# A change to a kernel

A Trainium2 kernel in Tile. Each change is traced through the code before it is run; then its result is given, and at the end why.

## The reference

~~~python
import jax, jax.numpy as jnp
from jax import lax
import numpy as np
D_MODEL = 2048
BATCH = 1
SEQ = 256
DEPTH = 1
FOX_HEADS = 8
FOX_HD = 128
FOX_WIDTH = FOX_HEADS * FOX_HD
Q_BLOCK = 128
MLSTM_HEADS = 4
MLSTM_DQK = 128
MLSTM_DV = 256
MLSTM_QK_WIDTH = MLSTM_HEADS * MLSTM_DQK
MLSTM_V_WIDTH = MLSTM_HEADS * MLSTM_DV
MLSTM_CHUNK = 64
D_FF = 5632
CONV_W = 3
EPS = 1e-6
OFF_FQ = 0
OFF_FK = OFF_FQ + FOX_WIDTH
OFF_FV = OFF_FK + FOX_WIDTH
OFF_FF = OFF_FV + FOX_WIDTH
OFF_MQ = OFF_FF + FOX_HEADS
OFF_MK = OFF_MQ + MLSTM_QK_WIDTH
OFF_MV = OFF_MK + MLSTM_QK_WIDTH
OFF_MO = OFF_MV + MLSTM_V_WIDTH
OFF_MI = OFF_MO + MLSTM_V_WIDTH
OFF_MF = OFF_MI + MLSTM_HEADS
OFF_GA = OFF_MF + MLSTM_HEADS
OFF_GM = OFF_GA + D_MODEL
D_IN = OFF_GM + D_MODEL
kernel_name = "hybrid_fox_mlstm_convffn"
def rmsnorm(x, g):
    x32 = x.astype(jnp.float32)
    y = x32 * lax.rsqrt(jnp.mean(x32 * x32, axis=-1, keepdims=True) + EPS)
    return (y * g.astype(jnp.float32)).astype(x.dtype)
def forgetting_attention(q, k, v, log_f):
    B, S, H, D = q.shape
    F = jnp.cumsum(log_f, axis=1).transpose(0, 2, 1)
    scale = D ** -0.5
    outs = []
    for blk in range(S // Q_BLOCK):
        q0, q1 = blk * Q_BLOCK, (blk + 1) * Q_BLOCK
        qb = q[:, q0:q1].astype(jnp.float32)
        kb = k[:, :q1].astype(jnp.float32)
        vb = v[:, :q1]
        logits = jnp.einsum('bqhd,bkhd->bhqk', qb, kb) * scale
        logits = logits + F[:, :, q0:q1, None] - F[:, :, None, :q1]
        q_pos = q0 + jnp.arange(Q_BLOCK)
        k_pos = jnp.arange(q1)
        causal = k_pos[None, :] <= q_pos[:, None]
        logits = jnp.where(causal, logits, -jnp.inf)
        p = jax.nn.softmax(logits, axis=-1)
        outs.append(jnp.einsum('bhqk,bkhd->bqhd', p.astype(vb.dtype), vb))
    return jnp.concatenate(outs, axis=1)
def mlstm_chunkwise(q, k, v, i_pre, log_f):
    B, S, H, DK = q.shape
    DV = v.shape[-1]
    L = MLSTM_CHUNK
    NC = S // L
    f32 = jnp.float32
    def chunks(a):
        return a.astype(f32).reshape(B, NC, L, H, a.shape[-1]).transpose(1, 0, 3, 2, 4)
    def gchunks(a):
        return a.astype(f32).reshape(B, NC, L, H).transpose(1, 0, 3, 2)
    qc = chunks(q) * (DK ** -0.5)
    kc, vc = chunks(k), chunks(v)
    ic, fc = gchunks(i_pre), gchunks(log_f)
    causal = jnp.tril(jnp.ones((L, L), dtype=bool))
    def step(carry, inp):
        C, n, m = carry
        qt, kt, vt, it, ft = inp
        b = jnp.cumsum(ft, axis=-1)
        dlog = b[..., :, None] - b[..., None, :] + it[..., None, :]
        dlog = jnp.where(causal, dlog, -jnp.inf)
        inter = b + m[..., None]
        m_row = jnp.maximum(inter, dlog.max(axis=-1))
        s = jnp.einsum('bhtd,bhsd->bhts', qt, kt) * jnp.exp(dlog - m_row[..., None])
        inter_w = jnp.exp(inter - m_row)
        num = inter_w[..., None] * jnp.einsum('bhtd,bhde->bhte', qt, C) + jnp.einsum('bhts,bhse->bhte', s, vt)
        den = inter_w * jnp.einsum('bhtd,bhd->bht', qt, n) + s.sum(axis=-1)
        h = num / jnp.maximum(jnp.abs(den), jnp.exp(-m_row))[..., None]
        bL = b[..., -1]
        w_log = bL[..., None] - b + it
        m_new = jnp.maximum(bL + m, w_log.max(axis=-1))
        decay = jnp.exp(bL + m - m_new)
        ws = jnp.exp(w_log - m_new[..., None])
        C_new = decay[..., None, None] * C + jnp.einsum('bhs,bhsd,bhse->bhde', ws, kt, vt)
        n_new = decay[..., None] * n + jnp.einsum('bhs,bhsd->bhd', ws, kt)
        return (C_new, n_new, m_new), h
    init = (jnp.zeros((B, H, DK, DV), f32), jnp.zeros((B, H, DK), f32), jnp.zeros((B, H), f32))
    _, hs = lax.scan(step, init, (qc, kc, vc, ic, fc))
    return hs.transpose(1, 0, 3, 2, 4).reshape(B, S, H, DV).astype(v.dtype)
def causal_dwconv(u, w, b):
    S = u.shape[1]
    up = jnp.pad(u, ((0, 0), (CONV_W - 1, 0), (0, 0)))
    out = b
    for j in range(CONV_W):
        out = out + up[:, j:j + S] * w[j]
    return out
def setup_inputs(seed: int = 0) -> dict:
    key = jax.random.key(seed)
    ks = jax.random.split(key, 20)
    nrm = lambda k, shape, s: jax.random.normal(k, shape, jnp.float32) * s
    L = DEPTH
    return {
        "x": nrm(ks[0], (BATCH, SEQ, D_MODEL), 1.0),
        "norm1_g": 1.0 + nrm(ks[1], (L, D_MODEL), 0.1),
        "w_in": nrm(ks[2], (L, D_MODEL, D_IN), D_MODEL ** -0.5),
        "fox_f_bias": jnp.linspace(1.0, 4.0, FOX_HEADS, dtype=jnp.float32)[None] + nrm(ks[3], (L, FOX_HEADS), 0.1),
        "q_norm_g": 1.0 + nrm(ks[4], (L, FOX_HD), 0.1),
        "k_norm_g": 1.0 + nrm(ks[5], (L, FOX_HD), 0.1),
        "m_i_bias": nrm(ks[6], (L, MLSTM_HEADS), 0.1),
        "m_f_bias": jnp.linspace(3.0, 6.0, MLSTM_HEADS, dtype=jnp.float32)[None] + nrm(ks[7], (L, MLSTM_HEADS), 0.1),
        "m_norm_g": 1.0 + nrm(ks[8], (L, MLSTM_HEADS, MLSTM_DV), 0.1),
        "w_proj_a": nrm(ks[9], (L, FOX_WIDTH, D_MODEL), FOX_WIDTH ** -0.5),
        "w_proj_m": nrm(ks[10], (L, MLSTM_V_WIDTH, D_MODEL), MLSTM_V_WIDTH ** -0.5),
        "w_out": nrm(ks[11], (L, D_MODEL, D_MODEL), D_MODEL ** -0.5),
        "norm2_g": 1.0 + nrm(ks[12], (L, D_MODEL), 0.1),
        "w_up": nrm(ks[13], (L, D_MODEL, 2 * D_FF), D_MODEL ** -0.5),
        "conv_w": nrm(ks[14], (L, CONV_W, 2 * D_FF), CONV_W ** -0.5),
        "conv_b": nrm(ks[15], (L, 2 * D_FF), 0.02),
        "w_down": nrm(ks[16], (L, D_FF, D_MODEL), D_FF ** -0.5),
    }
def reference(x, norm1_g, w_in, fox_f_bias, q_norm_g, k_norm_g, m_i_bias, m_f_bias,
              m_norm_g, w_proj_a, w_proj_m, w_out, norm2_g, w_up, conv_w, conv_b, w_down):
    B, S, _ = x.shape
    for l in range(DEPTH):
        h = rmsnorm(x, norm1_g[l])
        z = jnp.einsum('bsd,de->bse', h, w_in[l])
        fq = rmsnorm(z[..., OFF_FQ:OFF_FK].reshape(B, S, FOX_HEADS, FOX_HD), q_norm_g[l])
        fk = rmsnorm(z[..., OFF_FK:OFF_FV].reshape(B, S, FOX_HEADS, FOX_HD), k_norm_g[l])
        fv = z[..., OFF_FV:OFF_FF].reshape(B, S, FOX_HEADS, FOX_HD)
        f_logf = jax.nn.log_sigmoid((z[..., OFF_FF:OFF_MQ] + fox_f_bias[l]).astype(jnp.float32))
        a_out = forgetting_attention(fq, fk, fv, f_logf).reshape(B, S, FOX_WIDTH)
        mq = z[..., OFF_MQ:OFF_MK].reshape(B, S, MLSTM_HEADS, MLSTM_DQK)
        mk = z[..., OFF_MK:OFF_MV].reshape(B, S, MLSTM_HEADS, MLSTM_DQK)
        mv = z[..., OFF_MV:OFF_MO].reshape(B, S, MLSTM_HEADS, MLSTM_DV)
        m_o = jax.nn.sigmoid(z[..., OFF_MO:OFF_MI]).reshape(B, S, MLSTM_HEADS, MLSTM_DV)
        m_ipre = (z[..., OFF_MI:OFF_MF] + m_i_bias[l]).astype(jnp.float32)
        m_logf = jax.nn.log_sigmoid((z[..., OFF_MF:OFF_GA] + m_f_bias[l]).astype(jnp.float32))
        hm = mlstm_chunkwise(mq, mk, mv, m_ipre, m_logf)
        m_out = (rmsnorm(hm, m_norm_g[l]) * m_o).reshape(B, S, MLSTM_V_WIDTH)
        g_a = jax.nn.sigmoid(z[..., OFF_GA:OFF_GM])
        g_m = jax.nn.sigmoid(z[..., OFF_GM:D_IN])
        merged = (g_a * jnp.einsum('bse,ed->bsd', a_out, w_proj_a[l])
                  + g_m * jnp.einsum('bse,ed->bsd', m_out, w_proj_m[l]))
        x = x + jnp.einsum('bsd,de->bse', merged, w_out[l])
        h2 = rmsnorm(x, norm2_g[l])
        u = causal_dwconv(jnp.einsum('bsd,df->bsf', h2, w_up[l]), conv_w[l], conv_b[l])
        u_gate, u_val = u[..., :D_FF], u[..., D_FF:]
        x = x + jnp.einsum('bsf,fd->bsd', jax.nn.silu(u_gate) * u_val, w_down[l])
    return x
_drawn_inputs = setup_inputs
def setup_inputs(seed=0):
    import zlib
    import numpy as np
    out = dict(_drawn_inputs(seed))
    spreads = {}
    factors = {'q_norm_g': 3.284, 'k_norm_g': 2.945, 'm_i_bias': 200.0, 'conv_b': 4.05}
    for name, (base, spread) in spreads.items():
        noise = np.random.default_rng([zlib.crc32(name.encode()), seed]).standard_normal(out[name].shape)
        drawn = base * np.exp(spread * noise) if base else spread * noise
        out[name] = __import__('jax').numpy.asarray(drawn.astype(out[name].dtype))
    for name, factor in factors.items():
        out[name] = (out[name] * factor).astype(out[name].dtype)
    return out
~~~

## The kernel

This version passes the check below. Parts that the changes do not touch are left out, as marked.

~~~python
from contextlib import ExitStack
import numpy as np
import concourse.bass as bass
import concourse.tile as tile
from concourse import mybir
from concourse._compat import with_exitstack
from concourse.masks import make_causal_mask, make_identity, make_upper_triangular
F32 = mybir.dt.float32
F32R = mybir.dt.float32r
BF16 = mybir.dt.bfloat16
AF = mybir.ActivationFunctionType
ALU = mybir.AluOpType
AX = mybir.AxisListType
P = 128
D = 2048
S = 256
KD = D // P
FH, FD = 8, 128
MH, MDK, MDV = 4, 128, 256
FOXW = FH * FD
MW = MH * MDV
DFF = 5632
NF = DFF // P
EPS = 1e-6
BIG = 1e30
NG = 16
MOG = (348, 346, 346)
PLAIN = "p" * 8
G_PAIRS = "pSpSpSpp"
WO_PAIRS = "pSpSpSpp"
Y_PAIRS = "p" + "SZpSZSp" * 2 + "SZpSZpp"
N_S = len(Y_PAIRS) - Y_PAIRS.count("p")
C_G1, C_G2, C_QG, C_KG, C_MG, C_CONV = 0, 16, 32, 33, 34, 42
CST = C_CONV + 2 * NF * 4
class Lazy:
    def __init__(self, f):
        self.f = f
    def __getitem__(self, i):
        return self.f(i)
@with_exitstack
def trunk(ctx: ExitStack, tc: tile.TileContext, a):
    nc = tc.nc
    const = ctx.enter_context(tc.tile_pool(name="const", bufs=1))
    wpool = ctx.enter_context(tc.tile_pool(name="wpool", bufs=3))
    big = ctx.enter_context(tc.tile_pool(name="big", bufs=1))
    work = ctx.enter_context(tc.tile_pool(name="work", bufs=2))
    dram = ctx.enter_context(tc.tile_pool(name="dram", bufs=1, space=bass.MemoryType.DRAM))
    psacc = ctx.enter_context(tc.tile_pool(name="psacc", bufs=4, space=bass.MemoryType.PSUM))
    psaux = ctx.enter_context(tc.tile_pool(name="psaux", bufs=4, space=bass.MemoryType.PSUM))
    def acc_tile(name):
        return psacc.tile([P, 512], F32, tag="acc", name=name)
    def aux_tile(name):
        return psaux.tile([P, 512], F32, tag="aux", name=name)
    def a8(name, shape, dtype=F32):
        return big.tile([P, *shape], dtype, tag="a8", bufs=14, name=name)
    def scratch(name, shape, tag="w2k", bufs=4):
        return work.tile(shape, F32, tag=tag, bufs=bufs, name=name)
    def junk_tile(n):
        return work.tile([P, 512], BF16, tag="junk", bufs=1, name="junk")[:, :n]
    def small(name, shape, bufs=4):
        return work.tile(shape, F32, tag=f"s_{name}", bufs=bufs, name=name)
    chunks, subs_of = [], []
    def add_chunk(ap, n, pieces=None):
        at = 0
        for kind in pieces or (n // 2, n):
            own = isinstance(kind, str)
            subs_of.append((len(chunks), kind if own else "part", None if own else slice(at, kind)))
            at = at if own else kind
        chunks.append((ap, n, ap.tensor.name))
    def add_b(ap, n):
        for i in range(ap.shape[0]):
            add_chunk(ap[i], 4 * n)
# ... lines 73 to 75 left out
    z_sums = []
    def add_pairs(ap, patterns):
        for i, kind in enumerate("".join(patterns)):
            if kind == "Z":
                t = dram.tile([P, 2048], F32, name=f"t{len(z_sums)}")
                z_sums.append((t, ap[i]))
                add_chunk(ap[i][:, 512:], 1536, (1024, 1536))
                add_chunk(t, 2048)
            else:
                add_chunk(ap[i], 2048, ("b", "b21", "t13", "t24") if kind == "S" else None)
    def sums_in_dram(i):
        t, w = z_sums[i]
        q = lambda x, n: x[:, n * 512 : (n + 1) * 512]
        b12, b11, b22, b21 = (q(w, n) for n in range(4))
        put_to = lambda o, x: lambda: nc.gpsimd.dma_start(o, x)
        add_to = lambda o, x: lambda: nc.gpsimd.dma_start(o, x, accum_op=ALU.add)
        return [
            put_to(
                t[:, :1024].rearrange("p (i c) -> p i c", i=2),
                b12.unsqueeze(1).to_broadcast([P, 2, 512]),
            ),
            add_to(t[:, :1024], w[:, 512:1536]),
            put_to(q(t, 2), q(t, 0)), add_to(q(t, 2), b22),
            put_to(q(t, 3), q(t, 2)), add_to(q(t, 3), b21),
        ]
    for name in ("w_fox", "w_mqk", "w_mv"):
        add_b(a[name], 512)
    add_pairs(a["w_g"], [PLAIN] + [G_PAIRS] * 3)
    add_b(a["w_p"], 512)
    add_pairs(a["w_out"], [WO_PAIRS] * 2)
    n = len(subs_of)
    add_b(a["w_up"], 512)
    subs_of[n + 1], subs_of[n + 2] = subs_of[n + 2], subs_of[n + 1]
    add_pairs(a["w_dn"], [Y_PAIRS] * 2)
    raws, subs, s_tiles, last_of = {}, {}, {"of": None}, {}
    n_chunk = len(chunks)
    def load_chunk(i, part=None):
        if i >= n_chunk or (i in raws and part != 1):
            return
        src, n, _ = chunks[i]
        if i not in raws:
            raws[i] = wpool.tile([P, 2048], F32, tag="raw", bufs=3, name=f"raw{i}")
        c = slice(0, n) if part is None else slice(part * n // 2, (part + 1) * n // 2)
        nc.sync.dma_start(raws[i][:, c], src[:, c])
    def split_sub(j):
        if j >= len(subs_of) or j in subs:
            return
        i, kind, cols = subs_of[j]
        load_chunk(i)
        if j < KD:
            put(hT[j][:, 0, :], hT[j][:, 1, :], xT[j], cst[:, C_G1 + j : C_G1 + j + 1])
        n = 512 if kind == "b21" else cols.stop - cols.start if cols else chunks[i][1] // 2
        raw, sums = raws[i], s_tiles.get("sums")
        if kind == "part":
            src = raw[:, cols]
        elif kind == "b":
            src = raw[:, 512:1536]
            if s_tiles["of"] != chunks[i][2]:
                s_tiles["of"] = chunks[i][2]
                s_tiles["sums"] = a8(f"sums{i}", [2048])
            sums = s_tiles["sums"]
            with tc.issue_after(last_of["wl"].ins):
                nc.vector.tensor_tensor(
                    sums[:, :1024].rearrange("p (i c) -> p i c", i=2),
                    raw[:, :512].unsqueeze(1).to_broadcast([P, 2, 512]),
                    src.rearrange("p (i c) -> p i c", i=2), ALU.add,
                )
        elif kind == "b21":
            src = raw[:, 1536:]
            nc.vector.tensor_tensor(sums[:, 1024:1536], raw[:, 1024:1536], sums[:, :512], ALU.add)
        elif kind == "t13":
            src = sums[:, :1024]
            nc.vector.tensor_tensor(sums[:, 1536:], raw[:, 1536:], sums[:, 1024:1536], ALU.add)
        else:
            src = sums[:, 1024:]
        wh = wpool.tile([P, 1024], F32R, tag="wh", bufs=4, name=f"wh{j}")
        wl = wpool.tile([P, 1024], F32R, tag="wl", bufs=4, name=f"wl{j}")
        nc.scalar.activation(wh[:, :n], src, AF.Copy)
        last_of["wl"] = nc.vector.tensor_tensor(
            wl[:, :n], src, wh[:, :n].bitcast(F32), ALU.subtract
        )
        subs[j] = (wh[:, :n], wl[:, :n])
    state = {"sub": 0}
    def next_sub(ahead=2):
        j = state["sub"]
        state["sub"] = j + 1
        i = subs_of[j][0]
        for c in range(i, i + 3):
            load_chunk(c)
        for q in range(j, j + ahead):
            split_sub(q)
        return subs.pop(j)
    tasks = []
    def run_tasks(n):
        for _ in range(min(n, len(tasks))):
            tasks.pop(0)()
    def put(hi, lo, src, scale=None):
        if scale is None:
            nc.scalar.activation(hi, src, AF.Copy)
            return nc.vector.tensor_tensor(lo, src, hi.bitcast(F32), ALU.subtract)
        else:
            nc.scalar.activation(hi, src, AF.Copy, scale=scale)
            nc.vector.scalar_tensor_tensor(
                out=lo, in0=src, scalar=scale, in1=hi.bitcast(F32), op0=ALU.mult, op1=ALU.subtract
            )
    def operand(name, n=KD):
        ts = [a8(f"{name}{i}", [4, 2, S], F32R) for i in range((n + 3) // 4)]
        return [ts[k // 4][:, k % 4] for k in range(n)], [
            ts[m // 2][:, 2 * (m % 2) : 2 * (m % 2) + 2] for m in range(n // 2)
        ]
    def put_pair(pair, src):
        return put(pair[:, :, 0, :], pair[:, :, 1, :], src.rearrange("p (k s) -> p k s", k=2))
    def put_sums(src, dst, keep):
        a11, a21, a12, a22 = (src[:, i * P : (i + 1) * P] for i in range(4))
        n = 4 if keep else 3
        sv = scratch("sv", [P, n * P])
        s2, s3, s4 = (sv[:, i * P : (i + 1) * P] for i in range(3))
        s1 = sv[:, 3 * P :] if keep else a21
        nc.vector.tensor_tensor(s3, a11, a21, ALU.subtract)
        nc.vector.tensor_tensor(s1, a21, a22, ALU.subtract)
        nc.vector.tensor_tensor(s2, s1, a11, ALU.subtract)
        nc.vector.tensor_tensor(s4, a12, s2, ALU.add)
        put(dst[0], dst[1], sv)
    def mm(out, lhsT, rhs, start, stop):
        last_of["mm"] = nc.tensor.matmul(out, lhsT, rhs, start=start, stop=stop)
    def product_b(outs, act, k, wh, wl, first, last):
        for tok in range(2):
            t = slice(tok * P, (tok + 1) * P)
            for o, w in zip(outs[tok], wh):
                mm(o, act[k][:, 1, t], w, first, False)
            for o, w in zip(outs[tok], wh):
                mm(o, act[k][:, 0, t], w, False, False)
            for o, w in zip(outs[tok], wl):
                mm(o, act[k][:, 0, t], w, False, last)
    def block_b(name, act, n_k, n, k0=0, per_chunk=1, pool=acc_tile):
        outs = [[pool(f"{name}_{tok}")[:, :n]] for tok in range(2)]
        for k in range(0, n_k, 2):
            wh, wl = next_sub()
            for q in range(2):
                ws = slice(q * n, (q + 1) * n)
                product_b(
                    outs, act, k0 + k + q, [wh[:, ws]], [wl[:, ws]],
                    k + q == 0, k + q == n_k - 1,
                )
            if k % 4 == 2:
                run_tasks(per_chunk)
        return [o[0] for o in outs]
    def products_a(z, act, ks, wh, wl, first, last):
        for q in range(0, len(ks), 2):
            two = [(slice(i * P, (i + 1) * P), act[ks[i]]) for i in (q, q + 1)]
            for i, (ws, x) in enumerate(two):
                mm(z, wh[:, ws], x.rearrange("p l s -> p (l s)"), first and q + i == 0, False)
            for i, (ws, x) in enumerate(two):
                mm(z[:, :S], wl[:, ws], x[:, 0, :], False, last and q + i == len(ks) - 1)
    def half_a(z, act, s, tasks_per_sub=1):
        wh, wl = next_sub()
        products_a(z, act, range(8 * s, 8 * s + 8), wh, wl, s == 0, s == 1)
        run_tasks(tasks_per_sub)
    def block_a(name, act, pool=acc_tile):
        z = pool(name)
        for s in range(2):
            half_a(z, act, s)
        return z
    def s_block(name, pairs, s_ops, pattern, pools, dst, add=True, per_piece=0):
        q = [[pools[0](f"{name}q{tok}{h}") for h in range(2)] for tok in range(2)]
        ps, late, left = {}, [], len(pattern) - pattern.count("p")
        n_s = left
        def prod(out, x, w, c, first, last):
            wh, wl = w[0][:, c * 512 : (c + 1) * 512], w[1][:, c * 512 : (c + 1) * 512]
            mm(out, x[1], wh, first, False)
            mm(out, x[0], wh, False, False)
            mm(out, x[0], wl, False, last)
        def piece():
            w = next_sub(4)
            for _ in range(min(2, len(late))):
                late.pop(0)()
            run_tasks(per_piece)
            return w
        def tt(o, x, y, op=ALU.add):
            late.append(lambda: nc.vector.tensor_tensor(o, x, y, op))
        for m, kind in enumerate(pattern):
            def op(i, tok):
                t = slice(tok * P, (tok + 1) * P)
                return pairs[m][:, i, 0, t], pairs[m][:, i, 1, t]
            if kind == "p":
                last = m == len(pattern) - 1
                ws = [piece(), piece()] if last else []
                todo = (
                    [(i, tok, h) for h in range(2) for tok in range(2) for i in range(2)] if last
                    else [(i, tok, h) for i in range(2) for h in range(2) for tok in range(2)]
                )
                for i, tok, h in todo:
                    if i == len(ws):
                        ws.append(piece())
                    prod(q[tok][h], op(i, tok), ws[i], 1 - h, m == 0 and i == 0, last and i == 1)
                continue
            first, last = left == n_s, left == 1
            left -= 1
            s1, s2, s3, s4 = s_ops[m]
            w = piece()
            if first:
                ps = {i: pools[1](f"{name}p{i}") for i in (1, 5, 7, 6)}
            prod(ps[1], op(0, 0), w, 0, first, last)
            prod(q[0][1], s4, w, 1, False, False)
            prod(q[0][0], op(1, 0), piece(), 0, False, False)
            w = piece()
            prod(ps[5], s1, w, 0, first, last)
            prod(ps[7], s3, w, 1, first, last)
            w = piece()
            prod(ps[6], s2, w, 0, first, last)
            prod(q[1][0], op(1, 1), w, 1, False, False)
            if not last:
                continue
            c11, c12, c21, c22 = (dst(tok, h) for tok in range(2) for h in range(2))
            u2 = scratch("u2", [P, 512])
            if add:
                u3 = scratch("u3", [P, 512])
                late.append(lambda: nc.scalar.activation(u2, ps[1], AF.Copy))
                tt(c11, c11, ps[1])
                tt(u2, u2, ps[6])
# ... lines 296 to 300 left out
                tt(c22, c22, u3)
            else:
                late.append(lambda: nc.scalar.activation(c11, ps[1], AF.Copy))
                tt(u2, c11, ps[6])
                tt(c21, u2, ps[7])
                tt(c12, ps[5], u2, ALU.subtract)
                tt(c22, ps[5], c21, ALU.subtract)
        for f in late:
            f()
        return q
    def halves_added(z):
        t = scratch("sum", [P, S], tag="u1k", bufs=5)
        nc.scalar.activation(t, z[:, S:], AF.Copy)
        nc.vector.tensor_tensor(t, t, z[:, :S], ALU.add)
        return t
    cst = const.tile([P, CST], F32, name="cst")
    rows = const.tile([P, NG], F32, name="rows")
    nc.scalar.dma_start(cst[:, :C_CONV], a["cst"][:, :C_CONV])
    xts = [a8(f"xT{i}", [8, S]) for i in range(2)]
    xT = [xts[k // 8][:, k % 8] for k in range(KD)]
    hT, hT_pairs = operand("hT")
    def load_first(i):
        nc.sync.dma_start(
            xts[i // 4][:, 2 * (i % 4) : 2 * (i % 4) + 2, :], a["xT"][:, 2 * i : 2 * i + 2, :]
        )
        load_chunk(i, 0)
        load_chunk(i, 1)
# ... lines 328 to 332 left out
    for _ in range(9):
        nc.tensor.matmul(ps_warm, warm[:, :P], warm, start=True, stop=True)
    first = small("first", [P, 1], 1)
    nc.vector.memset(first, 0.0)
    nc.scalar.activation(first, first, AF.Square)
    ident = const.tile([P, P], F32, name="ident")
    identb = const.tile([P, P], BF16, name="identb")
    upper = const.tile([P, P], F32, name="upper")
    ones = const.tile([P, P], F32, name="ones")
    mhalf = const.tile([P, 8], F32, name="mhalf")
    seen = const.tile([P, 1], F32, name="seen")
    mask_qk = const.tile([P, P], BF16, name="mask_qk")
    mask_st = const.tile([P, P], BF16, name="mask_st")
    sel = const.tile([3 * 32, FH, P], BF16, name="sel")
    nFT = const.tile([3 * 32, S], BF16, name="nFT")
    MT = const.tile([3 * 32, S], BF16, name="MT")
    def when_there(x):
        return nc.gpsimd.tensor_copy(seen, x[:, :1].bitcast(F32))
    def make_constants():
# ... lines 352 to 369 left out
    def bf16_parts(parts, rest):
        for i, p in enumerate(parts):
            nc.vector.tensor_copy(p, rest)
            if i < 2:
                nc.vector.tensor_tensor(rest, rest, p, ALU.subtract)
    def rsqrt_mean(out, ss, n, tmp):
        nc.vector.tensor_scalar(tmp, ss, 1.0 / n, EPS, ALU.mult, ALU.add)
        nc.gpsimd.tensor_tensor(out, tmp, mhalf[:, : out.shape[1]], ALU.pow)
    rb = const.tile([P, S], F32, name="rb")
    r1, r2 = const.tile([P, 2], F32, name="r1"), const.tile([P, 2], F32, name="r2")
    def add_squares(ss, x):
        nc.scalar.activation(junk_tile(512), x, AF.Square, accum_out=ss)
    def norm(r, ss, n):
        t, v = small("ss", [P, 2], 1), small("v", [P, 2], 1)
        nc.vector.tensor_reduce(t, ss, AX.X, ALU.add)
        rsqrt_mean(r, t, n, v)
    def as_rows(r):
        dg = scratch("dg", [P, S], tag="u1k", bufs=5)
        for tok in range(2):
            nc.vector.tensor_scalar_mul(dg[:, tok * P : (tok + 1) * P], ident, r[:, tok : tok + 1])
        ps = aux_tile("ps_rb")
        mm(ps[:, :S], ones, dg, True, True)
        nc.scalar.activation(rb, ps[:, :S], AF.Copy)
    og = a8("og", [2, MW])
    g16 = const.tile([P, 2, NG], F32, name="g16")
    def gate_evac(z, n, at, c0):
        for tok in range(2):
            r = r1[:, tok : tok + 1]
            if c0:
                nc.vector.scalar_tensor_tensor(
                    out=g16[:, tok, :], in0=z[tok][:, :NG], scalar=r, in1=rows, op0=ALU.mult,
                    op1=ALU.add,
                )
            nc.scalar.activation(og[:, tok, at : at + n - c0], z[tok][:, c0:n], AF.Sigmoid, scale=r)
    xt = [a8(f"xt{tok}", [D]) for tok in range(2)]
    ss1 = const.tile([P, 2, 4], F32, name="ss1")
    z = [[acc_tile(f"mog{c}_{tok}")[:, :n] for c, n in enumerate(MOG[:2])] for tok in range(2)]
    for k in range(KD):
        wh, wl = next_sub()
# ... lines 409 to 427 left out
    at4 = const.tile([P, 2, MH], F32, name="at4")
    em = const.tile([P, 2, MH], F32, name="em")
    logf = const.tile([P, 2, 12], F32, name="logf")
    Fs = const.tile([P, 2, 12], F32, name="Fs")
# ... lines 432 to 450 left out
    def gates_b():
# ... lines 452 to 457 left out
        partb = work.tile([P, 3, 2, FH], BF16, tag="partb", bufs=1, name="partb")
# ... lines 459 to 465 left out
        for tok in range(2):
# ... lines 467 to 472 left out
    def gates_c():
        ps = aux_tile("ps_M")
        for tok in range(2):
            mm(ps[:, tok * MH : (tok + 1) * MH], rowM[:, tok * P : (tok + 1) * P],
               ident[:MH, :MH], True, True)
        bf16_parts([MT[32 * i : 32 * i + MH, :] for i in range(3)], rowM)
        m = small("m", [P, 2, MH], 1)
        nc.vector.tensor_tensor(
            m, Fs[:, :, FH:12], ps[:, : 2 * MH].rearrange("p (t h) -> p t h", h=MH), ALU.add
        )
        nc.scalar.activation(em, m, AF.Exp, scale=-1.0)
# ... lines 484 to 487 left out
    mv = big.tile([P, 2, MH, MDV + 2], F32, tag="mv", name="mv")
    nc.gpsimd.memset(mv[:, :, :, MDV:], 1.0)
    def transpose4(src, name):
        ps = aux_tile(name)
        for i in range(4):
            nc.tensor.transpose(ps[:, i * P : (i + 1) * P], src[:, i * P : (i + 1) * P], ident)
        return ps.rearrange("p (i s) -> p i s", i=4)
    def qk_evac(z, dst, b, gcol, scale, name):
        for tok in range(2):
            r = r1[:, tok : tok + 1]
# ... lines 498 to 511 left out
            def finish(tok=tok, qn=qn):
                ps = transpose4(qn, f"ps_{name}{b}{tok}")
                g = cst[:, gcol : gcol + 1]
                out = dst[:, 4 * b : 4 * b + 4, tok * P : (tok + 1) * P]
                nc.vector.tensor_scalar(out, ps, g, scale, ALU.mult, ALU.mult)
# ... lines 517 to 524 left out
    def whole(pair):
        v = scratch("gv", [P, 2, S])
        nc.vector.tensor_tensor(
            v, pair[:, :, 0, :].bitcast(F32), pair[:, :, 1, :].bitcast(F32), ALU.add
        )
        return v
    def normalised(m):
        v = whole(hT_pairs[m])
        nc.vector.tensor_tensor(v, v, rb.unsqueeze(1).to_broadcast([P, 2, S]), ALU.mult)
        put_pair(hN_pairs[m], v.rearrange("p k s -> p (k s)"))
    def gate_sums(m):
        i = g_sums.index(m)
        if i % 2 == 0:
            g_ops["tile"] = a8(f"gs{i}", [2, 2, 512], F32R)
        t, v = g_ops["tile"][:, i % 2], whole(hN_pairs[m])
        put_sums(v.rearrange("p k s -> p (k s)"), (t[:, 0], t[:, 1]), True)
        g_ops[m] = [
            (t[:, 0, c * P : (c + 1) * P], t[:, 1, c * P : (c + 1) * P]) for c in (3, 0, 1, 2)
        ]
    tasks.extend([lambda m=m: normalised(m) for m in range(KD // 2)])
    for b in range(2):
        z = block_b(f"fv{b}", hT, KD, 512)
        for tok in range(2):
# ... lines 548 to 552 left out
    def fox0(h):
        ps = aux_tile(f"ps_s{h}")
        for q0, n, o in ((0, P, 0), (P, S, P)):
            out = ps[:, o : o + n]
            mm(out, qT[:, h, q0 : q0 + P], kT[:, h, :n], True, False)
            mm(out, sel[:, h, :], nFT[:, :n], False, False)
            mm(ps[:, o + q0 : o + q0 + P], identb, mask_qk, False, True)
        live["s", h] = ps
# ... lines 561 to 573 left out
    def fox2(h):
        p = live.pop(("p", h))
        ps = aux_tile(f"ps_t{h}")
        for i in range(3):
            nc.tensor.transpose(ps[:, i * P : (i + 1) * P], p[:, i * P : (i + 1) * P], ident)
        pT = scratch("pT", [P, 512])
        nc.vector.tensor_copy(pT[:, P : 2 * P], ps[:, P : 2 * P])
        nc.vector.tensor_copy(pT[:, 0:P], ps[:, 0:P])
        nc.vector.tensor_copy(pT[:, 2 * P : 3 * P], ps[:, 2 * P : 3 * P])
        live["pT", h] = pT
    def fox3(h):
        pT = live.pop(("pT", h))
        ps = aux_tile(f"ps_o{h}")
        e = slice(h * FD, (h + 1) * FD)
        mm(ps[:, :S], fv[:, 0, e], pT[:, :S], True, False)
        mm(ps[:, P:S], fv[:, 1, e], pT[:, S : S + P], False, True)
        put(am[h][:, 0, :], am[h][:, 1, :], ps[:, :S])
    def pipelined(stages, n):
        for t in range(n + len(stages) - 1):
            for i in range(len(stages) - 1, -1, -1):
                if 0 <= t - i < n:
                    tasks.append(lambda f=stages[i], h=t - i: f(h))
    pipelined((fox0, fox1, fox2, fox3), FH)
    for dst, scale, name in ((mqT, MDK**-0.5, "mq"), (mkT, 1.0, "mk")):
        for h in range(MH):
            t = halves_added(block_a(f"{name}{h}", hT))
            nc.vector.scalar_tensor_tensor(
                out=dst[:, h, :], in0=t, scalar=scale, in1=rb, op0=ALU.mult, op1=ALU.mult
            )
    for b in range(2):
        z = block_b(f"mv{b}", hT, KD, 512, per_chunk=2)
        for tok in range(2):
            nc.scalar.activation(
                mv[:, tok, 2 * b : 2 * b + 2, :MDV],
                z[tok].rearrange("p (h e) -> p h e", h=2), AF.Copy, scale=r1[:, tok : tok + 1],
            )
    def ml0(h):
        ps, pm = aux_tile(f"ps_ks{h}"), aux_tile(f"ps_km{h}")
        for s0, n, o in ((0, S, 0), (P, P, S)):
            mm(ps[:, o : o + n], mkT[:, h, s0 : s0 + P], mqT[:, h, s0 : s0 + n], True, True)
            mm(pm[:, o : o + n], sel[:, h, :], MT[:, s0 : s0 + n], True, False)
            mm(pm[:, o : o + P], identb, mask_st, False, True)
        live["ks", h] = (ps, pm)
    def ml1(h):
        ps, pm = live.pop(("ks", h))
        w = scratch("wt", [P, 512])
        for i, sl in enumerate((slice(0, S), slice(S, S + P))):
            nc.scalar.activation(
                w[:, sl], pm[:, sl], AF.Exp, bias=at4[:, i, h : h + 1], scale=-1.0
            )
        nc.vector.tensor_tensor(w[:, : S + P], w[:, : S + P], ps[:, : S + P], ALU.mult)
        live["wt", h] = w
    def ml2(h):
        w = live.pop(("wt", h))
        n = MDV + 2
        out = [aux_tile(f"ps_n{h}{tok}") for tok in range(2)]
        mm(out[0][:, :n], w[:, :P], mv[:, 0, h, :], True, True)
        mm(out[1][:, :n], w[:, P:S], mv[:, 0, h, :], True, False)
        mm(out[1][:, :n], w[:, S : S + P], mv[:, 1, h, :], False, True)
        live["n", h] = out
    def ml3(h):
# ... lines 635 to 637 left out
        for tok in range(2):
            t = slice(tok, tok + 1)
            den = out[tok][:, MDV : MDV + 1]
            nc.vector.tensor_copy(v[:, t], den)
        nc.vector.scalar_tensor_tensor(
            out=dn, in0=v, scalar=-1.0, in1=v, op0=ALU.mult, op1=ALU.max
        )
        nc.vector.tensor_tensor(dn, dn, em[:, :, h], ALU.max)
        nc.vector.reciprocal(dn, dn)
        for tok in range(2):
            t = slice(tok, tok + 1)
            junk = junk_tile(MDV)
            nc.scalar.activation(
# ... lines 651 to 654 left out
        for tok in range(2):
# ... lines 656 to 661 left out
    def ml4(h):
        mo = live.pop(("mo", h))
        ps = aux_tile(f"ps_mt{h}")
        for tok in range(2):
            for i in range(2):
                nc.tensor.transpose(
                    ps[:, i * S + tok * P : i * S + (tok + 1) * P],
                    mo[:, tok * MDV + i * P : tok * MDV + (i + 1) * P], ident,
                )
        for i in range(2):
            c, k = C_MG + 2 * h + i, FH + 2 * h + i
            put(am[k][:, 0, :], am[k][:, 1, :], ps[:, i * S : (i + 1) * S], cst[:, c : c + 1])
    pipelined((ml0, ml1, ml2, ml3, ml4), MH)
    def ml4_last():
        with tc.issue_after(last_of["mm"].ins):
            ml4(MH - 1)
    tasks[-1:] = [*(lambda m=m: gate_sums(m) for m in g_sums), ml4_last]
    gates = []
    for b in range(4):
        gt = a8(f"gate{b}", [2, 1024])
        pools = (acc_tile, aux_tile) if b % 2 == 0 else (aux_tile, acc_tile)
        dst = lambda tok, h, gt=gt: gt[:, tok, h * 512 : (h + 1) * 512]
        q = s_block(f"g{b}", hN_pairs, g_ops, G_PAIRS if b else PLAIN, pools, dst, False, 2)
        if b == 0:
            run_tasks(len(tasks))
        for h in range(2):
            for tok in range(2):
                v, z = dst(tok, h), q[tok][h]
                if b:
                    nc.vector.tensor_tensor(v, v, z, ALU.add)
                nc.scalar.activation(v, v if b else z, AF.Sigmoid)
        gates.append(gt)
    mT, mT_pairs = operand("mT")
    wo_sums = [m for m, kind in enumerate(WO_PAIRS) if kind == "S"]
    wo_tile = a8("ws", [2, 2, 3 * P], F32R)
    wo_tiles = [wo_tile[:, 0], wo_tile[:, 1], big.tile([P, 2, 3 * P], F32R, tag="mv", name="ws2")]
    wo_ops = {}
    def merged_pair(m, ms):
        ps = (aux_tile if m < 6 else acc_tile)(f"ps_m{m}")
        for i in range(2):
            for tok in range(2):
                c = (2 * m + i) % 4 * P
                nc.tensor.transpose(
                    ps[:, i * S + tok * P : i * S + (tok + 1) * P], ms[tok][:, c : c + P], ident
                )
        if m not in wo_sums:
            put_pair(mT_pairs[m], ps)
            return
        v = scratch("mv", [P, 512])
        nc.scalar.activation(v, ps, AF.Copy)
        t = wo_tiles[wo_sums.index(m)]
        put_sums(v, (t[:, 0], t[:, 1]), False)
        put_pair(mT_pairs[m], v)
        wo_ops[m] = [(mT_pairs[m][:, 0, 0, P:], mT_pairs[m][:, 0, 1, P:])] + [
            (t[:, 0, c * P : (c + 1) * P], t[:, 1, c * P : (c + 1) * P]) for c in range(3)
        ]
    for b in range(4):
        if b % 2 == 0:
            mg = a8(f"mg{b}", [2, 2, 512])
        ms = [mg[:, b % 2, tok] for tok in range(2)]
        c = slice(b % 2 * 512, (b % 2 + 1) * 512)
        for g in range(2):
            z = block_b(f"p{g}{b}", am, 8, 512, k0=8 * g)
            for tok in range(2):
                gt = gates[2 * g + b // 2][:, tok, c]
                if g == 0:
                    nc.vector.tensor_tensor(ms[tok], z[tok], gt, ALU.mult)
                else:
                    t = scratch("mt", [P, 512])
                    nc.vector.tensor_tensor(t, z[tok], gt, ALU.mult)
                    nc.vector.tensor_tensor(ms[tok], ms[tok], t, ALU.add)
        tasks.extend([lambda m=m, ms=ms: merged_pair(m, ms) for m in (2 * b, 2 * b + 1)])
    x2 = [a8(f"x2{tok}", [D]) for tok in range(2)]
    xs = dram.tile([P, 2, D], F32, name="xs")
    for tok in range(2):
        nc.gpsimd.dma_start(x2[tok], a["x"][tok * P : (tok + 1) * P, :])
    h2, _ = operand("h2")
    ss2 = const.tile([P, 2, 4], F32, name="ss2")
    def transposed(k):
        ps = (aux_tile if k < KD // 2 else acc_tile)(f"ps_h{k}")
        for i in range(2):
            for tok in range(2):
                nc.tensor.transpose(
                    ps[:, i * S + tok * P : i * S + (tok + 1) * P],
                    x2[tok][:, (k + i) * P : (k + i + 1) * P], ident,
                )
        for i in range(2):
            c = C_G2 + k + i
            put(h2[k + i][:, 0, :], h2[k + i][:, 1, :], ps[:, i * S : (i + 1) * S], cst[:, c : c + 1])
    for b in range(2):
        pools = (aux_tile, acc_tile) if b == 0 else (acc_tile, aux_tile)
        dst = lambda tok, h, b=b: x2[tok][:, b * 1024 + h * 512 : b * 1024 + (h + 1) * 512]
        if b == 1:
            late_tasks = list(tasks)
            tasks.clear()
        q = s_block(f"wo{b}", mT_pairs, wo_ops, WO_PAIRS, pools, dst, True, 1 - b)
        if b == 1:
            for f in late_tasks:
                f()
        for h in range(2):
            for tok in range(2):
                v = dst(tok, h)
                nc.vector.tensor_tensor(v, v, q[tok][h], ALU.add)
                add_squares(ss2[:, tok, 2 * b + h : 2 * b + h + 1], v)
        for tok in range(2):
            c = slice(b * 1024, (b + 1) * 1024)
            nc.gpsimd.dma_start(xs[:, tok, c], x2[tok][:, c])
        tasks.extend([lambda k=k: transposed(k) for k in range(8 * b, 8 * b + 8, 2)])
    g_tiles, g_pairs = operand("ghl", NF)
    s_dram = dram.tile([P, N_S * 6 * P], F32R, name="s_dram")
    ubuf = [const.tile([P, S + 2], F32, name=f"u{i}") for i in range(3)]
    for u in ubuf:
        nc.gpsimd.memset(u[:, :2], 0.0)
    def up_evac(f, z):
        u = ubuf[f % 3]
        t = halves_added(z)
        nc.vector.tensor_tensor(u[:, 2:], t, rb, ALU.mult)
        w = [cst[:, C_CONV + 4 * f + i : C_CONV + 4 * f + i + 1] for i in range(4)]
        t = scratch("t", [P, S], tag="u1k", bufs=5)
        nc.scalar.activation(t, u[:, 2:], AF.Identity, scale=w[2], bias=w[3])
        for i in (1, 0):
            nc.vector.scalar_tensor_tensor(
                out=t, in0=u[:, i : i + S], scalar=w[i], in1=t, op0=ALU.mult, op1=ALU.add
            )
        return t
    ups = [aux_tile(f"up{i}") for i in range(2)]
    half_a(ups[0], h2, 0, 2)
    tasks.extend([lambda: norm(r2, ss2, D), lambda: as_rows(r2)])
    half_a(ups[1], h2, 0, 2)
    half_a(ups[0], h2, 1)
    half_a(ups[1], h2, 1)
    n_s = 0
    for j in range(NF):
        for i in range(2):
            z = ups[i] if j == 0 else block_a(f"up{2 * j + i}", h2, aux_tile)
            t = up_evac(2 * j + i, z)
            if i == 0:
                sg = scratch("sg", [P, S], tag="u1k", bufs=5)
                nc.scalar.activation(sg, t, AF.Silu)
        if j % 2 == 0:
            gv = scratch("gv", [P, 512])
        nc.vector.tensor_tensor(gv[:, (j % 2) * S : (j % 2 + 1) * S], sg, t, ALU.mult)
        now = [(i, j - 1 - 3 * i) for i in range(len(z_sums)) if 0 <= j - 1 - 3 * i < 6]
        if now:
            with tc.issue_after(when_there(gv[:, (j % 2) * S :]).ins):
                for i, step in now:
                    sums_in_dram(i)[step]()
        if j % 2 == 0:
            continue
        m = j // 2
        if Y_PAIRS[m] != "p":
            se = big.tile([P, 2, 3 * P], F32R, tag="mv", name=f"se{m}")
            put_sums(gv, (se[:, 0], se[:, 1]), False)
            nc.gpsimd.dma_start(
                s_dram[:, n_s * 6 * P : (n_s + 1) * 6 * P], se.rearrange("p l c -> p (l c)")
            )
            n_s += 1
        put_pair(g_pairs[m], gv)
    s_pos = [m for m, kind in enumerate(Y_PAIRS) if kind != "p"]
    ring = []
    def load_sums():
        i = len(ring) % (N_S // 2) * 12 * P
        if len(ring) < N_S:
            ring.append(a8(f"s_ops{len(ring)}", [12 * P], F32R))
            nc.gpsimd.dma_start(ring[-1], s_dram[:, i : i + 12 * P])
    def sums_of(b, m):
        g, (r, i) = g_pairs[m], divmod(s_pos.index(m) + b * N_S, 2)
        if i == 0:
            load_sums()
        at = [ring[r][:, q * P : (q + 1) * P] for q in range(6 * i, 6 * i + 6)]
        return [(g[:, 0, 0, P:], g[:, 0, 1, P:])] + [(at[c], at[3 + c]) for c in range(3)]
    load_sums()
    for b in range(2):
        pools = (acc_tile, aux_tile) if b == 0 else (aux_tile, acc_tile)
        xr = big.tile([P, 2, 1024], F32, tag="mv", name=f"xr{b}")
        c0 = b * 1024
        nc.gpsimd.dma_start(xr, xs[:, :, c0 : c0 + 1024])
        dst = lambda tok, h, xr=xr: xr[:, tok, h * 512 : (h + 1) * 512]
        y_ops = Lazy(lambda m, b=b: sums_of(b, m))
        q = s_block(f"y{b}", g_pairs, y_ops, Y_PAIRS, pools, dst)
        for h in range(2):
            for tok in range(2):
                v = dst(tok, h)
                nc.vector.tensor_tensor(v, v, q[tok][h], ALU.add)
                c = c0 + h * 512
                nc.sync.dma_start(a["out"][tok * P : (tok + 1) * P, c : c + 512], v)
def _blocks(w, n, kt=4):
    k, cols = w.shape
    w = w.reshape(k // (kt * P), kt, P, cols // n, n).transpose(3, 0, 2, 1, 4)
    return np.ascontiguousarray(w).reshape(-1, P, kt * n)
def _pairs(w):
    k, n = w.shape
    w = w.reshape(k // (2 * P), 2, P, n // 1024, 2, 512)[:, :, :, :, ::-1]
    return np.ascontiguousarray(w.transpose(3, 0, 2, 1, 4, 5)).reshape(-1, P, 2048)
def _layout(i):
    w_in = np.asarray(i["w_in"])[0]
    o = np.cumsum([0, FOXW, FOXW, FOXW, FH, MH * MDK, MH * MDK, MW, MW, MH, MH, D, D])
    part = [w_in[:, o[n] : o[n + 1]] for n in range(12)]
    fq, fk, fv, ff, mq, mk, mv, mo, mi, mf, ga, gm = part
    mog = np.concatenate([ff, mf, mi, mo], axis=1)
    x = np.asarray(i["x"])[0]
    kp = lambda v: np.asarray(v).reshape(-1, P).T
    w_up = np.asarray(i["w_up"])[0]
    halves = lambda w: np.stack(
        [w[..., :DFF].reshape(*w.shape[:-1], NF, P), w[..., DFF:].reshape(*w.shape[:-1], NF, P)],
        axis=-2,
    ).reshape(*w.shape[:-1], 2 * DFF)
    conv = np.concatenate([np.asarray(i["conv_w"])[0], np.asarray(i["conv_b"])], axis=0)
    conv = halves(conv).reshape(4, 2 * NF, P).transpose(2, 1, 0).reshape(P, -1)
    cst = np.concatenate(
        [kp(i["norm1_g"]), kp(i["norm2_g"]), kp(i["q_norm_g"]), kp(i["k_norm_g"]),
         kp(i["m_norm_g"]), conv], axis=1
    )
    rows = np.concatenate(
        [np.asarray(i[n]).reshape(1, -1) for n in ("fox_f_bias", "m_f_bias", "m_i_bias")],
        axis=1,
    )
    return {
        "x": x,
        "xT": x.reshape(S, KD, P).transpose(2, 1, 0),
# ... lines 882 to 886 left out
        "w_mqk": _blocks(np.concatenate([mq, mk], axis=1), P, kt=KD),
        "w_mv": _blocks(mv, 512),
        "w_g": _pairs(np.concatenate([ga, gm], axis=1)),
        "w_p": _blocks(np.concatenate([i["w_proj_a"][0], i["w_proj_m"][0]], axis=0), 512),
        "w_out": _pairs(np.asarray(i["w_out"])[0]),
        "w_up": _blocks(halves(w_up), P, kt=KD),
        "w_dn": _pairs(np.asarray(i["w_down"])[0]),
    }
def kernel(**inputs):
    import concourse.bacc as bacc
    from concourse.bass_utils import run_bass_kernel_spmd
    nc = bacc.Bacc("TRN2", target_bir_lowering=False, num_devices=1)
    arrays, aps = {}, {}
    for name, v in _layout(inputs).items():
        v = np.ascontiguousarray(v)
        arrays[f"in_{name}"] = v
        aps[name] = nc.dram_tensor(
            f"in_{name}", v.shape, mybir.dt.from_np(v.dtype), kind="ExternalInput"
        ).ap()
    aps["out"] = nc.dram_tensor("out_y", (S, D), F32, kind="ExternalOutput").ap()
    with tile.TileContext(nc) as tc:
        trunk(tc, aps)
    r = run_bass_kernel_spmd(nc, [arrays], core_ids=[0])
    return np.ascontiguousarray(r.results[0]["out_y"]).reshape(1, S, D)
~~~

## The check

Each version is built for the chip and then run in the instruction-level simulator with its race detector on. The run must end, and the outputs must be finite and agree with the reference within bounds. A version can fail by a data race, a semaphore race, a deadlock, NaN or inf, wrong values, a read of memory that it has not written, or a refusal by the build. The simulator fills memory that was never written with NaN and refuses most reads of bytes that still belong to an earlier tile. Tile gives a tile its slot at its first write; tiles of one tag take their slots in the order in which the code first writes them, while other ready work may be reordered; a deadlock over slots is found when the kernel is built. The race detector takes semaphore waits and drains, with what follows from them, as order. Queue order serves between TensorE's matmuls and transposes, except in the row-tile case below; on another engine it does not order a compute instruction's write after an earlier compute instruction's read, whatever the distance. It also counts as data races, when nothing orders them, two engines on one PSUM bank and 32-partition quadrant, reads included; two matmuls from different row tiles of one tiling mode into one bank and quadrant; and two Pool instructions in which different Q7 cores both read or both write the same 16 partitions, the cores being counted from each operand's start partition. A wait on an engine's compute instruction covers its earlier compute instructions. Most reads of SBUF or PSUM bytes last written under another tensor's name are refused, padding included.

## Change 1, to the kernel above

~~~diff
--- before.py
+++ after.py
@@ -28,8 +28,7 @@
 PLAIN = "p" * 8
 G_PAIRS = "pSpSpSpp"
 WO_PAIRS = "pSpSpSpp"
-Y_PAIRS = "p" + "SZpSZSp" * 2 + "SZpSZpp"
-N_S = len(Y_PAIRS) - Y_PAIRS.count("p")
+Y_PAIRS = ("p" + "SZp" * 6 + "Zpp", "ppSp" + "SZp" * 5 + "Zpp")
 C_G1, C_G2, C_QG, C_KG, C_MG, C_CONV = 0, 16, 32, 33, 34, 42
 CST = C_CONV + 2 * NF * 4
 class Lazy:
@@ -106,7 +105,7 @@
     n = len(subs_of)
     add_b(a["w_up"], 512)
     subs_of[n + 1], subs_of[n + 2] = subs_of[n + 2], subs_of[n + 1]
-    add_pairs(a["w_dn"], [Y_PAIRS] * 2)
+    add_pairs(a["w_dn"], Y_PAIRS)
     raws, subs, s_tiles, last_of = {}, {}, {"of": None}, {}
     n_chunk = len(chunks)
     def load_chunk(i, part=None):
@@ -151,6 +150,7 @@
         wh = wpool.tile([P, 1024], F32R, tag="wh", bufs=4, name=f"wh{j}")
         wl = wpool.tile([P, 1024], F32R, tag="wl", bufs=4, name=f"wl{j}")
         nc.scalar.activation(wh[:, :n], src, AF.Copy)
+        last_of["wh"] = wh
         last_of["wl"] = nc.vector.tensor_tensor(
             wl[:, :n], src, wh[:, :n].bitcast(F32), ALU.subtract
         )
@@ -768,7 +768,12 @@
             nc.gpsimd.dma_start(xs[:, tok, c], x2[tok][:, c])
         tasks.extend([lambda k=k: transposed(k) for k in range(8 * b, 8 * b + 8, 2)])
     g_tiles, g_pairs = operand("ghl", NF)
-    s_dram = dram.tile([P, N_S * 6 * P], F32R, name="s_dram")
+    y_seven = [[m for m, kind in enumerate(x) if kind != "p"] for x in Y_PAIRS]
+    s_at, kept = {}, set(y_seven[0]) ^ set(y_seven[1])
+    for m in sorted(set(y_seven[0] + y_seven[1])):
+        end = max([x.stop for x in s_at.values()], default=0)
+        s_at[m] = slice(end, end + (8 if m in kept else 6) * P)
+    s_dram = dram.tile([P, max(x.stop for x in s_at.values())], F32R, name="s_dram")
     ubuf = [const.tile([P, S + 2], F32, name=f"u{i}") for i in range(3)]
     for u in ubuf:
         nc.gpsimd.memset(u[:, :2], 0.0)
@@ -790,7 +795,6 @@
     half_a(ups[1], h2, 0, 2)
     half_a(ups[0], h2, 1)
     half_a(ups[1], h2, 1)
-    n_s = 0
     for j in range(NF):
         for i in range(2):
             z = ups[i] if j == 0 else block_a(f"up{2 * j + i}", h2, aux_tile)
@@ -809,42 +813,50 @@
         if j % 2 == 0:
             continue
         m = j // 2
-        if Y_PAIRS[m] != "p":
-            se = big.tile([P, 2, 3 * P], F32R, tag="mv", name=f"se{m}")
-            put_sums(gv, (se[:, 0], se[:, 1]), False)
+        if m in s_at:
+            n = 4 if m in kept else 3
+            se = big.tile([P, 2, 4 * P], F32R, tag="mv", name=f"se{m}")[:, :, : n * P]
+            put_sums(gv, (se[:, 0], se[:, 1]), m in kept)
             nc.gpsimd.dma_start(
-                s_dram[:, n_s * 6 * P : (n_s + 1) * 6 * P], se.rearrange("p l c -> p (l c)")
-            )
-            n_s += 1
+                s_dram[:, s_at[m]].rearrange("p (l c) -> p l c", l=2), se
+            )
         put_pair(g_pairs[m], gv)
-    s_pos = [m for m, kind in enumerate(Y_PAIRS) if kind != "p"]
+    wanted = [m for x in y_seven for m in x]
     ring = []
     def load_sums():
-        i = len(ring) % (N_S // 2) * 12 * P
-        if len(ring) < N_S:
-            ring.append(a8(f"s_ops{len(ring)}", [12 * P], F32R))
-            nc.gpsimd.dma_start(ring[-1], s_dram[:, i : i + 12 * P])
+        ms = wanted[2 * len(ring) : 2 * len(ring) + 2]
+        if ms:
+            ring.append(a8(f"s_ops{len(ring)}", [2, 8 * P], F32R))
+        for i, m in enumerate(ms):
+            n = s_at[m].stop - s_at[m].start
+            nc.gpsimd.dma_start(ring[-1][:, i, :n], s_dram[:, s_at[m]])
     def sums_of(b, m):
-        g, (r, i) = g_pairs[m], divmod(s_pos.index(m) + b * N_S, 2)
-        if i == 0:
+        g, (r, i) = g_pairs[m], divmod(y_seven[b].index(m) + b * len(y_seven[0]), 2)
+        if i == 0 or r == len(ring):
             load_sums()
-        at = [ring[r][:, q * P : (q + 1) * P] for q in range(6 * i, 6 * i + 6)]
-        return [(g[:, 0, 0, P:], g[:, 0, 1, P:])] + [(at[c], at[3 + c]) for c in range(3)]
+        n = 4 if m in kept else 3
+        at = [ring[r][:, i, q * P : (q + 1) * P] for q in range(2 * n)]
+        s1 = (at[3], at[7]) if m in kept else (g[:, 0, 0, P:], g[:, 0, 1, P:])
+        return [s1] + [(at[c], at[n + c]) for c in range(3)]
     load_sums()
     for b in range(2):
         pools = (acc_tile, aux_tile) if b == 0 else (aux_tile, acc_tile)
         xr = big.tile([P, 2, 1024], F32, tag="mv", name=f"xr{b}")
         c0 = b * 1024
-        nc.gpsimd.dma_start(xr, xs[:, :, c0 : c0 + 1024])
         dst = lambda tok, h, xr=xr: xr[:, tok, h * 512 : (h + 1) * 512]
         y_ops = Lazy(lambda m, b=b: sums_of(b, m))
-        q = s_block(f"y{b}", g_pairs, y_ops, Y_PAIRS, pools, dst)
+        def load_x(xr=xr, c0=c0):
+            with tc.issue_after(when_there(last_of["wh"]).ins):
+                nc.gpsimd.dma_start(xr, xs[:, :, c0 : c0 + 1024])
+        tasks.extend([lambda: None] * 24 + [load_x])
+        q = s_block(f"y{b}", g_pairs, y_ops, Y_PAIRS[b], pools, dst, True, 1)
         for h in range(2):
             for tok in range(2):
                 v = dst(tok, h)
                 nc.vector.tensor_tensor(v, v, q[tok][h], ALU.add)
                 c = c0 + h * 512
-                nc.sync.dma_start(a["out"][tok * P : (tok + 1) * P, c : c + 512], v)
+                q_out = nc.gpsimd if b == 0 else nc.sync
+                q_out.dma_start(a["out"][tok * P : (tok + 1) * P, c : c + 512], v)
 def _blocks(w, n, kt=4):
     k, cols = w.shape
     w = w.reshape(k // (kt * P), kt, P, cols // n, n).transpose(3, 0, 2, 1, 4)
~~~

### Trace

1. Hunks in the diff's order.
 - `Y_PAIRS` becomes two strings and `N_S` goes.
 - `add_pairs(a["w_dn"], Y_PAIRS)`: the chunk list, the sub list, `z_sums` and the DRAM tiles `t{i}`.
 - `last_of["wh"] = wh`: a Python reference to the newest `wh` tile.
 - `y_seven`, `s_at`, `kept`: offsets into `s_dram`, now of variable width.
 - `n_s` goes; `se` (tag "mv") is allocated at 4·P and sliced to `n`; the store to `s_dram` is a 3-D pattern.
 - `load_sums`/`sums_of`: `s_ops` (tag "a8") is [2, 8·P], filled by up to two DMAs, with new indices.
 - `load_x`: the `xr` load (tag "mv") becomes a task behind a Pool read of `wh`; `s_block` gets `per_piece` 1.
 - Block 0's output DMAs move to `nc.gpsimd`.

2. Patterns. The first is "p" + 18 + "Zpp" = 22 characters, the second "ppSp" + 15 + "Zpp" = 22. Joined they give 44 entries; `_pairs` of w_down gives 22 row pairs × 2 column blocks = 44. Sevens of block 0: {1,2,4,5,7,8,10,11,13,14,16,17,19}, 13. Block 1: {2,4,5,7,8,10,11,13,14,16,17,19}, 12. So `kept` = {1}. Both start with "p", so `m == 0 and i == 0` still opens the q banks. Both end "Zpp", the same tail as the old string, so the `late` pieces at the end have the same room.

3. Does every Z sum get finished in DRAM? Z counts are 7 and 6, so 13 chains, against 12 before. `now` takes `j - 1 - 3 * i` in 0..5; for i = 12 that is j = 37..42, and j runs to 43. All six steps are emitted. The first t load comes only in the y phase: the last up sub loads chunks c..c+2, which reach w_dn chunks 0 (p) and 1 (S); t0 is chunk 3. Every t read is therefore traced after its writes.

4. Raw and sub lookahead. Every chunk has at least two subs (p 2, S 4, Z 2+2). With `next_sub(4)`, if j is the second sub of chunk i, then j+3 lies in chunk i+2 at the furthest. `for c in range(i, i + 3)` covers it with `raw` bufs=3, and chunk i-1 has been split fully by then. The new neighbours "pZ" and "pppp" across the blocks obey the same count. `sums` is one tile for the name of `w_dn`, first written at m = 1's "b"; later S entries rewrite it after the previous "t24" split was traced, so Tile orders the rewrite.

5. Is m = 1 right in both blocks? Without keep, `s1 = ... else a21` overwrites a21 in `gv`, so `put_pair` stores s1 in that place, and a "p" use of that pair would be wrong. Only m = 1 is seven in one block and plain in the other. It takes `put_sums(..., True)`, which puts s1 into `sv[:, 3 * P :]` and leaves `gv` alone. Block 1's "p" at m = 1 therefore reads the true a21. m = 2 is Z in block 0 and S in block 1, seven in both, so the overwritten a21 is never read as plain there.

6. s_dram layout. s_at[1] = 0..1024, s_at[2] = 1024..1792, and 12·768 + 1024 = 10240 in all, with no overlap. The store views the range as (l c) with l = 2, and `se` is [P, 2, n·P]: 2·384 or 2·512. Hi occupies the first n·P, lo the next. `sums_of` reads `at[c], at[n + c]`, and for n = 4 s1 is `(at[3], at[7])`, the fourth part hi and lo. Order s2, s3, s4 from `sv` matches `[s1] + ...`. The unused tail of `se` is neither written nor read.

7. Ring indices. `wanted` has 25 entries, giving 13 ring tiles, the last with one entry.
 - m = 1, b = 0: index 0, r = 0, i = 0; loads ring[1].
 - m = 19, b = 0: index 12, r = 6, i = 0; loads ring[7].
 - m = 2, b = 1: index 13, r = 6, i = 1, already filled by `wanted[12:14]` = 19, 2.
 - m = 4, b = 1: index 14, r = 7; loads ring[8].
 - m = 19, b = 1: index 24, r = 12, i = 0; `wanted[26:28]` is empty, nothing is allocated.

 Slices read are 2n·P wide, exactly what the DMA wrote in row i, so no unwritten bytes are read.

8. a8 slots. `s_ops` is 2·1024·4 = 8192 bytes, equal to `sums` ([2048] F32), so the slot does not grow. In the y phase 11 `ghl` tiles, `sums` and two ring tiles make 14 = bufs. Could ring[r+1] wait for ever? It needs ring[r-1] back, whose last readers are matmuls of index 2r-1, traced before index 2r. The wait ends.

9. "mv" slot. `se` is 2·512·4 = 4096 bytes and `xr` 8192, below mv's 2·4·258·4 = 8256. First-write order: the `se` tiles (last at j = 39), xr0, xr1. xr1 waits for block 0's output DMAs, which are traced earlier on the Pool queue and take their data from Vector adds.

10. Is `xr` loaded before it is read? `tasks` holds 24 no-ops and `load_x`; the earlier tasks drained over the many up sub-blocks. Pieces in block 0: 9·2 + 13·4 = 70; in block 1: 10·2 + 12·4 = 68. Piece 25 falls in m = 7 of block 0 (22 pieces through m = 6) and in m = 8 of block 1 (24 through m = 7). The `late` operations on c11..c22 are appended at m = 19, afterwards. Part of `s_block` is left out, but the omitted lines sit between these tt calls. `xs` was written in the w_out phase, so its bytes exist.

11. The added Pool read. `when_there(last_of["wh"])` takes `wh[:, :1].bitcast(F32)`, SBUF and legal for Pool; column 0 is written by the Copy of every kind of sub. At piece 25 that tile is sub j+3, still live, and the read is traced before its slot is reused. `seen` is written from partition 0 each time, so the same Q7 core serves the same partitions.
 Can a cycle form? The copy waits for ScalarE's wh(j+3), which waits for PE on sub j-1. Those matmuls and the ones ahead of them on PE need ring tiles whose DMAs were traced ahead of `load_x` (in block 0, up to ring[2], at m = 4's start). `issue_after` then only places the Pool DMA behind the copy. No cycle is visible.

12. Output on `nc.gpsimd` is F32 to F32, SBUF to DRAM, plain. The Trainium skill says queues do not order dependent DMAs, only completion semaphores do; the reuse of `xr` is a tracked slot release, and the out regions of the two blocks are disjoint columns. Block 1's ring loads queued behind these DMAs wait for block 0's end, which needs nothing later on Pool, as ring[6] and ring[7] were issued at or before m = 19.

13. Weighing: no fault was found. The riskiest new access is ring[6], shared between blocks (m = 19 of block 0, m = 2 of block 1); it is closed by `+ b * len(y_seven[0])` agreeing with `wanted`. The next is the plain use of m = 1, closed by `m in kept`. What remains is the scheduler's handling of Pool order under full a8 slots. The forecast is a pass.

Verdict before the run: it passes the check (chance of passing: 88 in 100).

### Result

The version passed the check. It also gave the right result on a Trainium2 chip.

## Why change 1 passed

A near version produced NaN or inf:

~~~text
NonfiniteError: t13_88 has 65536 nan elements, 25%
~~~

From that version to this one (the hunks that bear on the fault; 5 others are left out):

~~~diff
--- before.py
+++ after.py
@@ -29,5 +29,5 @@
 G_PAIRS = "pSpSpSpp"
 WO_PAIRS = "pSpSpSpp"
-Y_PAIRS = ("p" + "SZp" * 6 + "Zpp", "ppZp" + "SZp" * 5 + "Zpp")
+Y_PAIRS = ("p" + "SZp" * 6 + "Zpp", "ppSp" + "SZp" * 5 + "Zpp")
 C_G1, C_G2, C_QG, C_KG, C_MG, C_CONV = 0, 16, 32, 33, 34, 42
 CST = C_CONV + 2 * NF * 4
~~~

The tightest place is the DRAM sum chains. Each Z gives one `t{i}`, whose six DMAs are issued one per `j`: `if 0 <= j - 1 - 3 * i < 6`, with `j` ending at NF - 1 = 43. Chain `i` needs `j` = 3i + 1 to 3i + 6, so i = 12 is the last that fits (37 to 42).

This version has Z counts 7 and 6, so 13 chains, i = 0 to 12, and all are finished. The kernel before had 12, the last at `j` = 34 to 39.

The near version's second string had "ppZp", giving 7 + 7 = 14. Chain 13 would need `j` = 40 to 45: steps 0 to 3 ran at 40 to 43, while steps 4 and 5, `put_to(q(t, 3), q(t, 2))` and its add, were never emitted. Columns 1536 to 2047 of t13 stayed unwritten: 128 × 512 = 65536 elements, 25% of 128 × 2048, exactly the message. The suffix of `t13_88` is likely a builder's number. Changing that Z to S ("ppSp") removes chain 13.

The rule comes from the code (the step window against `range(NF)`) and from the simulator's NaN fill of unwritten memory.

The trace in hindsight. The forecast was right. Step 3 decided it: it counted 13 chains and ran i = 12 to `j` = 42, inside 43, which is the margin the near version overran. Step 13 named ring[6] as the riskiest access, but the near run broke at step 3's place. Step 10 rested partly on left-out lines of `s_block`. The result settles, for the build and the simulator, step 11's question about a cycle through the Pool copy and step 13's remaining doubt about Pool order under full a8 slots; the chip run gave the right result as well.

To carry over. When a pattern change adds deferred work that is issued a step per loop trip, compute the last item's last trip and compare it with the loop's end, since steps past it are silently never emitted.
